# A change to a kernel

A Trainium2 kernel in Tile for eight cores. Each change is traced through the code before it is run; then its result is given, and at the end why.

## The inputs

From the reference program:

~~~python
D_MODEL = 1024
BATCH = 1
SEQ = 1024
DEPTH = 1
CHUNK = 64
Q_BLOCK = 128
SB_HEADS = 8
SB_HEAD_DIM = 64
SB_WIDTH = SB_HEADS * SB_HEAD_DIM
HG_HEADS = 4
HG_HEAD_DIM = 128
HG_WIDTH = HG_HEADS * HG_HEAD_DIM
N_BRANCHES = 2
IN_COLS = 3 * SB_WIDTH + 4 * HG_WIDTH + N_BRANCHES * D_MODEL
N_EXPERTS = 64
TOP_K = 8
N_GROUPS = 8
TOPK_GROUPS = 4
EXPERT_DIM = 256
SHARED_DIM = 256
ROUTED_SCALE = 2.5
DISPATCH_BLOCK = 256
N_MOD = 6
EPS = 1e-6
kernel_name = 'chunk_causal_sb_hgrn2_moe_block'
_drawn_inputs = setup_float32
def setup_float32(seed: int = 0) -> dict:
    key = jax.random.key(0)
    ks = jax.random.split(key, 22)
    f32 = jnp.float32
    L, D = DEPTH, D_MODEL
    def nrm(k, shape, scale):
        return jax.random.normal(k, shape, f32) * scale
    return {
        'x': nrm(ks[0], (BATCH, SEQ, D), 1.0),
        'c': nrm(ks[1], (BATCH, D), 1.0),
        'w_ada': nrm(ks[2], (L, D, N_MOD * D), 0.5 * D ** -0.5),
        'b_ada': nrm(ks[3], (L, N_MOD * D), 0.02),
        'norm1_g': 1.0 + nrm(ks[4], (L, D), 0.02),
        'w_in': nrm(ks[5], (L, D, IN_COLS), D ** -0.5),
        'sb_q_norm_g': 1.0 + nrm(ks[6], (L, SB_HEAD_DIM), 0.02),
        'sb_k_norm_g': 1.0 + nrm(ks[7], (L, SB_HEAD_DIM), 0.02),
        'hg_lb_logits': nrm(ks[8], (DEPTH + 1, HG_WIDTH), 0.1),
        'hg_norm_g': 1.0 + nrm(ks[9], (L, HG_HEAD_DIM), 0.02),
        'w_branch_sb': nrm(ks[10], (L, SB_WIDTH, D), SB_WIDTH ** -0.5),
        'w_branch_hg': nrm(ks[11], (L, HG_WIDTH, D), HG_WIDTH ** -0.5),
        'w_out': nrm(ks[12], (L, D, D), D ** -0.5),
        'norm2_g': 1.0 + nrm(ks[13], (L, D), 0.02),
        'w_router': nrm(ks[14], (L, D, N_EXPERTS), D ** -0.5),
        'router_bias': nrm(ks[15], (L, N_EXPERTS), 0.01),
        'w_e_gate': nrm(ks[16], (L, N_EXPERTS, D, EXPERT_DIM), D ** -0.5),
        'w_e_up': nrm(ks[17], (L, N_EXPERTS, D, EXPERT_DIM), D ** -0.5),
        'w_e_down': nrm(ks[18], (L, N_EXPERTS, EXPERT_DIM, D), EXPERT_DIM ** -0.5),
        'w_s_gate': nrm(ks[19], (L, D, SHARED_DIM), D ** -0.5),
        'w_s_up': nrm(ks[20], (L, D, SHARED_DIM), D ** -0.5),
        'w_s_down': nrm(ks[21], (L, SHARED_DIM, D), SHARED_DIM ** -0.5),
    }
def setup_float32(seed=0):
    import zlib
    import numpy as np
    out = dict(_drawn_inputs(seed))
    spreads = {}
    factors = {'norm1_g': 4.263,
     'sb_q_norm_g': 23.255,
     'sb_k_norm_g': 25.587,
     'hg_lb_logits': 7.787,
     'hg_norm_g': 6.083,
     'norm2_g': 7.397,
     'router_bias': 5.227}
    for name, (base, spread) in spreads.items():
        noise = np.random.default_rng([zlib.crc32(name.encode()), seed]).standard_normal(out[name].shape)
        drawn = base * np.exp(spread * noise) if base else spread * noise
        out[name] = __import__('jax').numpy.asarray(drawn.astype(out[name].dtype))
    for name, factor in factors.items():
        out[name] = (out[name] * factor).astype(out[name].dtype)
    return out
def setup_inputs():
    return {k: jnp.asarray(v).astype(jnp.bfloat16) for k, v in setup_float32(0).items()}
~~~

## The kernel

This version passes the check below. Parts that the changes do not touch are left out, as marked.

~~~python
import concourse.bass as bass
from concourse import mybir
F32 = mybir.dt.float32
BF = mybir.dt.bfloat16
F16 = mybir.dt.float16
AF = mybir.ActivationFunctionType
OP = mybir.AluOpType
AX = mybir.AxisListType
I32 = mybir.dt.int32
NF = 6
NB = 8 + NF
ALL = ("core_a", "core_b", "hbm")
GRP = [list(range(8))]
def input_shard_spec():
    return {
        "w_ada": (None, None, ALL),
        "b_ada": (None, ALL),
    }
def kernel(tc, ins, outs):
    nc = tc.nc
    V, S, G, T, Y = nc.vector, nc.scalar, nc.gpsimd, nc.tensor, nc.sync
    out = outs[0]
# ... lines 23 to 26 left out
    with es:
        cst = es.enter_context(tc.sbuf_pool(name="cst", bufs=1))
        sm = cst.tile([30, 128], BF, name="sm")
# ... lines 30 to 33 left out
        idb = cst.tile([128, 128], BF, name="idb")
        idf = cst.tile([128, 128], F32, name="idf")
        onesf = cst.tile([128, 128], F32, name="onesf")
        G.memset(onesf[:], 1.0)
        G.affine_select(out=idf[:], in_=onesf[:], pattern=[[-1, 128]], compare_op=OP.is_equal, fill=0.0, base=0, channel_multiplier=1)
        G.tensor_copy(idb[:], idf[:])
        mh = cst.tile([128, 16], F32, name="mh")
        G.memset(mh[:], -0.5)
        h2d = nc.dram_tensor("h2d", [1152, 1024], BF)
        accd = nc.dram_tensor("accd", [1152, 1024], BF)
        A1 = cst.tile([128, 8], F32, name="A1")
        A2 = cst.tile([128, 8], F32, name="A2")
        modall = cst.tile([128, 8, 6], F32, name="modall")
        mv = modall[:].rearrange("p r j -> p (r j)")
        smT = cst.tile([128, 32], F32, name="smT")
        r1 = cst.tile([128, 8], F32, name="r1")
        mine_o = cst.tile([128, 8, 128], F32, name="mine_o")
        oall = cst.tile([128, 8, 128], F32, name="oall")
        sgn = cst.tile([128, 512], F32, name="sgn")
        sgm = cst.tile([128, 2048], F32, name="sgm")
        xo = cst.tile([128, 1024], BF, name="xo")
        x1 = cst.tile([128, 1024], F32, name="x1")
        g2B = cst.tile([128, 1024], F32, name="g2B")
        h2T = cst.tile([128, 2, 8, 128], BF, name="h2T")
        h2hi = cst.tile([128, 1024], BF, name="h2hi")
        gates = cst.tile([128, 64], F32, name="gates")
        gall = cst.tile([128, 8, 64], F32, name="gall")
        esM = es.enter_context(contextlib.ExitStack())
        R1 = esM.enter_context(tc.sbuf_pool(name="R1", bufs=1, side="right"))
        wb = R1.tile([128, 8, 1024], BF, name="wb")
        wo = R1.tile([128, 8, 1024], BF, name="wo")
        wr = R1.tile([128, 8, 64], BF, name="wr")
        rbias = R1.tile([128, 64], BF, name="rbias")
        ngb = R1.tile([128, 128], BF, name="ngb")
        g1B = R1.tile([128, 1024], F32, name="g1B")
        A2B = R1.tile([128, 1024], F32, name="A2B")
        s2B = R1.tile([128, 1024], F32, name="s2B")
        esP = es.enter_context(contextlib.ExitStack())
        ps = esP.enter_context(tc.psum_pool(name="ps", bufs=2))
        def bank(nm, tag, bufs=2):
            return ps.tile([128, 512], F32, name=nm, tag=tag, bufs=bufs)
        def bankT(nm):
            return ps.tile([128, 8, 128], BF, name=nm, tag="t", bufs=2)
# ... lines 77 to 80 left out
        hTo = A0.tile([128, 2, 8, 128], BF, name="hTo")
        nat = A0.tile([128, 8, 256], F32, name="nat")
        fT = A0.tile([128, 1024], F32, name="fT")
        hqT = A0.tile([128, 1024], F32, name="hqT")
        lbc = A0.tile([128, 2], F32, name="lbc")
        bT = A0.tile([128, 2], F32, name="bT")
        ggb = A0.tile([128, 2, 64], BF, name="ggb")
        lrow = A0.tile([2, 128], BF, name="lrow")
        tmp = A0.tile([128, 1024], F32, name="tmp")
        fg = A0.tile([128, 1024], F32, name="fg")
        gc = A0.tile([128, 16, 64], F32, name="gc")
        ge = A0.tile([128, 16, 64], F32, name="ge")
        rst = A0.tile([128, 16, 64], BF, name="rst")
        eref = A0.tile([128, 16], F32, name="eref")
        elst = A0.tile([128, 16], F32, name="elst")
        edf = A0.tile([128, 16], F32, name="edf")
        G.memset(rst[:], 1.0)
        G.memset(rst[:, :, 0:1], 0.0)
        Q1 = A0.tile([128, 8, 128], BF, name="Q1")
        K1 = A0.tile([128, 8, 128], BF, name="K1")
        K2 = A0.tile([128, 8, 128], BF, name="K2")
        QT = A0.tile([128, 8, 128], BF, name="QT")
        K1T = A0.tile([128, 8, 128], BF, name="K1T")
        K2T = A0.tile([128, 8, 128], BF, name="K2T")
        vhl = A0.tile([128, 8, 128], BF, name="vhl")
        gg = A0.tile([128, 64], F32, name="gg")
        rs = A0.tile([128, 16], F32, name="rs")
# ... lines 108 to 113 left out
        cm = A0.tile([128, 128], F32, name="cm")
        G.affine_select(out=cm[:], in_=onesf[:], pattern=[[1, 128]], compare_op=OP.is_ge, fill=0.0, base=0, channel_multiplier=-1)
        G.memset(cm[0:64, 64:128], 0.0)
        with contextlib.ExitStack() as e1:
            u1 = e1.enter_context(tc.sbuf_pool(name="u1", bufs=1))
            wada = u1.tile([128, 8, 768], BF, name="wada")
            xa = u1.tile([128, 8, 1024], BF, name="xa")
            wt = u1.tile([128, 8, 256], BF, name="wt")
            sq, sqv = (hTo[:, h].rearrange("p k c -> p (k c)") for h in range(2))
            wt16 = u1.tile([128, 8, 256], F16, name="wt16")
            rB = u1.tile([128, 1024], F32, name="rB")
            xT = u1.tile([128, 8, 1024], BF, name="xT")
            wh = u1.tile([128, 8, 256], BF, name="wh")
            wl = u1.tile([128, 8, 256], BF, name="wl")
            wn = u1.tile([128, 8, 256], BF, name="wn")
# ... lines 129 to 144 left out
            with tc.manual_schedule(engines={mybir.EngineType.PE, mybir.EngineType.Activation, mybir.EngineType.DVE}):
# ... lines 146 to 150 left out
                cs = u1.tile([128, 8], F32, name="cs")
                csh = u1.tile([128, 8, 2], BF, name="csh")
# ... lines 153 to 161 left out
                mmine = u1.tile([128, 6], F32, name="mmine")
# ... lines 163 to 166 left out
                ss = u1.tile([128, 8], F32, name="ss")
                for t in range(8):
# ... lines 169 to 172 left out
                    if t % 4 != 3:
                        V.tensor_tensor_reduce(sqv, xa[:, t, :], xa[:, t, :], 1.0, 0.0, OP.mult, OP.add, ss[:, t:t + 1])
                    else:
                        S.activation(sq, xa[:, t, :], AF.Square, accum_out=ss[:, t:t + 1])
            V.tensor_scalar(r1[:], ss[:], 1.0 / 1024, 1e-6, OP.mult, OP.add)
            G.tensor_tensor(r1[:], r1[:], mh[:, 0:8], OP.pow)
            rhl1 = u1.tile([128, 2, 8], BF, name="rhl1")
            V.tensor_copy(rhl1[:, 0, :], r1[:])
            V.tensor_sub(rhl1[:, 1, :], r1[:], rhl1[:, 0, :])
            for c in range(2):
                prb = bank("prb", "z")
                for t in range(4):
                    for h in range(2):
                        T.matmul(prb[:, t * 128:(t + 1) * 128], lhsT=rhl1[:, h, c * 4 + t:c * 4 + t + 1].to_broadcast([128, 128]), rhs=idb[:], start=h == 0, stop=h == 1)
                S.copy(rB[:, c * 512:(c + 1) * 512], prb[:])
            V.tensor_scalar(A1[:], mv[:, 8:16], 1.0, None, OP.add)
            V.tensor_mul(A1[:], A1[:], smT[:, 8:16])
            sh1_hl = u1.tile([128, 8, 2], BF, name="sh1_hl")
            V.tensor_copy(sh1_hl[:, :, 0], mv[:, 0:8])
            V.tensor_sub(sh1_hl[:, :, 1], mv[:, 0:8], sh1_hl[:, :, 0])
            for k in range(8):
                S.activation(wt16[:, k, :], wt[:, k, :], AF.Copy, scale=A1[:, k:k + 1])
                V.tensor_scalar(wh[:, k, :], wn[:, k, :], A1[:, k:k + 1], None, OP.mult)
                V.scalar_tensor_tensor(wl[:, k, :], in0=wn[:, k, :], scalar=A1[:, k:k + 1], in1=wh[:, k, :], op0=OP.mult, op1=OP.subtract)
            V.tensor_scalar(A2[:], mv[:, 32:40], 1.0, None, OP.add)
            V.tensor_mul(A2[:], A2[:], smT[:, 16:24])
            rhls = []
            rowv = ((g1B, mv[:, 16:24]), (A2B, A2[:]), (s2B, mv[:, 24:32]), (g2B, mv[:, 40:48]))
            for j, (dst, srow) in enumerate(rowv):
                rhl = A0.tile([128, 2, 8], BF, name=f"rhl{j}")
                G.tensor_copy(rhl[:, 0, :], srow)
                G.tensor_sub(rhl[:, 1, :], srow, rhl[:, 0, :])
                rhls.append(rhl)
            lrf = u1.tile([2, 128], F32, name="lrf")
            V.tensor_copy(lrf[:], lrow[:])
            pl = bank("pl", "h")
            T.transpose(pl[:, 0:2], lrf[:], idf[0:2, 0:2])
            ld = u1.tile([128, 1], F32, name="ld")
            ll = u1.tile([128, 2], F32, name="ll")
# ... lines 212 to 218 left out
            for k in range(8):
                for h in range(2):
                    T.matmul(pb[:, 0:256], lhsT=sh1_hl[:, k, h:h + 1].to_broadcast([128, 128]), rhs=wn[:, k, :], start=(k == 0 and h == 0), stop=(k == 7 and h == 1))
            bnat = u1.tile([128, 256], F32, name="bnat")
            S.copy(bnat[:], pb[:, 0:256])
# ... lines 224 to 228 left out
            bt1 = u1.tile([128, 2], F32, name="bt1")
# ... lines 230 to 234 left out
            sso = u1.tile([128, 1], F32, name="sso")
            ro = u1.tile([128, 1], F32, name="ro")
            S.activation(sq, xo[:], AF.Square, accum_out=sso[:])
            V.tensor_scalar(ro[:], sso[:], 1.0 / 1024, 1e-6, OP.mult, OP.add)
            G.tensor_tensor(ro[:], ro[:], mh[:, 0:1], OP.pow)
            pro = bank("pro", "o", 1)
            T.matmul(pro[:, 0:128], lhsT=ro[:].to_broadcast([128, 128]), rhs=idf[:], start=True, stop=True)
            roB = u1.tile([128, 128], F32, name="roB")
            V.tensor_copy(roB[:], pro[:, 0:128])
            V.tensor_mul(xoT, pT[:], roB[:].unsqueeze(1).to_broadcast([128, 8, 128]))
            G.tensor_tensor(xoT, xoT, A1[:].unsqueeze(2).to_broadcast([128, 8, 128]), OP.mult)
            G.tensor_tensor(xoT, xoT, mv[:, 0:8].unsqueeze(2).to_broadcast([128, 8, 128]), OP.add)
            G.tensor_copy(hTo[:, 0], xoT)
            G.tensor_tensor(hTo[:, 1], xoT, hTo[:, 0], OP.subtract)
            for m, dst in ((0, fT), (1, hqT)):
                for c in range(2):
# ... lines 251 to 261 left out
            V.tensor_tensor_scan(gc[:].rearrange("p a b -> p (a b)"), rst[:].rearrange("p a b -> p (a b)"), fg[:], 0.0, OP.mult, OP.add)
            V.tensor_sub(ge[:], gc[:], gc[:, :, 31:32].to_broadcast([128, 16, 64]))
            S.activation(tmp[:], gef, AF.Exp)
            S.activation(fg[:], gef, AF.Exp, scale=-1.0)
# ... lines 266 to 273 left out
            def operands(g):
                a, z = g * 4, g * 4 + 4
                pT = bankT("pT")
                for i in range(4):
                    T.transpose(pT[:, i, :], Q1[:, a + i, :], idb[:])
                    T.transpose(pT[:, 4 + i, :], K1[:, a + i, :], idb[:])
                S.copy(QT[:, a:z, :], pT[:, 0:4, :])
                S.copy(K1T[:, a:z, :], pT[:, 4:8, :])
                pT = bankT("pT")
                for i in range(4):
                    T.transpose(pT[:, i, :], K2[:, a + i, :], idb[:])
                S.copy(K2T[:, a:z, :], pT[:, 0:4, :])
            for t in range(8):
                pn = bank("pn", "h")
                for k in range(8):
                    if k < 7:
                        T.matmul(pn[:, 0:256], lhsT=xT[:, k, t * 128:(t + 1) * 128], rhs=wh[:, k, :], start=k == 0, stop=False)
                    T.matmul(pn[:, 0:256], lhsT=xT[:, k, t * 128:(t + 1) * 128], rhs=wl[:, k, :], start=False, stop=False, skip_group_check=True)
                T.matmul(pn[:, 0:256], lhsT=xT[:, 7, t * 128:(t + 1) * 128], rhs=wh[:, 7, :], start=False, stop=True)
                V.scalar_tensor_tensor(nat[:, t, :], in0=pn[:, 0:256], scalar=r1[:, t:t + 1], in1=bnat[:], op0=OP.mult, op1=OP.add)
                if t == 7:
                    operands(0)
                if t % 4 == 3:
# ... lines 297 to 301 left out
                    G.tensor_tensor(rs[:, 8 * g:8 * g + 8], rs[:, 8 * g:8 * g + 8], mh[:, 0:8], OP.pow)
                    V.tensor_mul(qk[:, a:z], qk[:, a:z], rsv[:, a:z, :].unsqueeze(3).to_broadcast([128, 4, 2, 64]))
                    V.tensor_mul(qk[:, a:z, 1, :], qk[:, a:z, 1, :], gg[:].unsqueeze(1).to_broadcast([128, 4, 64]))
                    S.copy(Q1[:, a:z, 0:64], qk[:, a:z, 0, :])
                    V.tensor_sub(Q1[:, a:z, 64:128], qk[:, a:z, 0, :], Q1[:, a:z, 0:64])
                    kb = qk[:, a:z, 1, :].unsqueeze(2).to_broadcast([128, 4, 2, 64])
                    K1v = K1[:, a:z, :].rearrange("p t (a d) -> p t a d", a=2)
                    S.copy(K1v, kb)
# ... lines 310 to 314 left out
        for ch in range(3):
            wg = u2.tile([128, 8, 512], BF, name="wg", bufs=3)
            Y.dma_start(out=wg[:], in_=ins["w_in"][0][:, 3072 + (ch + 1) % 5 * 512:3584 + (ch + 1) % 5 * 512].rearrange("(k p) c -> p k c", p=128))
            wgs.append(wg)
        st = u2.tile([128, 16, 64], F32, name="st")
        Y.dma_start(out=wb[:, 0:4, :], in_=ins["w_branch_sb"][0].rearrange("(k p) c -> p k c", p=128))
# ... lines 321 to 323 left out
        Y.dma_start(out=wr[:], in_=ins["w_router"][0].rearrange("(k p) c -> p k c", p=128))
        Y.dma_start(out=rbias[:], in_=ins["router_bias"][0:1, :].to_broadcast([128, 64]))
        for t in range(9):
            Y.dma_start(out=accd[t * 128:(t + 1) * 128, :], in_=zb)
        Y.dma_start(out=h2d[1024:1152, :], in_=zb)
        for ch in range(3, 5):
            wg = u2.tile([128, 8, 512], BF, name="wg", bufs=3)
            Y.dma_start(out=wg[:], in_=ins["w_in"][0][:, 3072 + (ch + 1) % 5 * 512:3584 + (ch + 1) % 5 * 512].rearrange("(k p) c -> p k c", p=128))
            wgs.append(wg)
        V.memset(st[:, 0, :], 0.0)
        G.tensor_copy(keA[:, :, 0, :], ke[:].rearrange("p (a h b) -> p a h b", h=2, b=32)[:, :, 0, :])
# ... lines 335 to 339 left out
        def gate_mm(i):
            ch, m = divmod(i, 16)
            if m == 0:
                gpl.append(bank("pg", "z") if ch < 1 else bank("pg", "g", 1))
            pg, k, h = gpl[ch], m // 2, m % 2
            T.matmul(pg[:], lhsT=hTo[:, h, k, :], rhs=wgs[ch][:, k, :], start=m == 0, stop=m == 15)
            if m == 15 and ch == 4:
                sg = u2.tile([128, 512], F32, name="sg")
                S.activation(sg[:], pg[:], AF.Sigmoid)
                V.tensor_mul(sgn[:], pg[:], sg[:])
                sg3 = sgn[:].rearrange("p (h d) -> p h d", d=128)
                G.tensor_tensor(sg3, sg3, ngb[:].unsqueeze(1).to_broadcast([128, 4, 128]), OP.mult)
            elif m == 15:
                S.activation(sgm[:, ch * 512:(ch + 1) * 512], pg[:], AF.Sigmoid)
        def att1(b):
            n = 128 * (b + 1)
            kap = u2.tile([128, 1024], F32, name="kap", bufs=2)
            Pb = u2.tile([128, 1025], F32, name="Pb", bufs=2)
            ab = u2.tile([128, 1024], BF, name="ab", bufs=2)
            for c0 in range(0, n, 512):
                w = min(512, n - c0)
                pz = bank("pz", "z")
                T.matmul(pz[:, 0:w], lhsT=QT[:, b, :], rhs=K1T[:].rearrange("p t c -> p (t c)")[:, c0:c0 + w], start=True, stop=False)
                T.matmul(pz[:, 0:w], lhsT=QT[:, b, :], rhs=K2T[:].rearrange("p t c -> p (t c)")[:, c0:c0 + w], start=False, stop=True)
                S.activation(kap[:, c0:c0 + w], pz[:, 0:w], AF.Sigmoid, scale=-0.125)
            G.affine_select(out=kap[:, n - 128:n], in_=kap[:, n - 128:n], pattern=[[-1, 128]], compare_op=OP.is_gt, fill=1.0, base=0, channel_multiplier=1)
# ... lines 366 to 370 left out
        def att2(b):
            ab = kaps[b]
            pa = bankT("pT")
            for t in range(b + 1):
                T.transpose(pa[:, t, :], ab[:, t * 128:(t + 1) * 128], idb[:])
            aT = u2.tile([128, 8, 128], BF, name="aT", bufs=2)
            S.copy(aT[:, 0:b + 1, :], pa[:, 0:b + 1, :])
            return aT
        def att3(b, aT):
            po = bank("po", "o", 1)
            for t in range(b + 1):
                T.matmul(po[:, 0:128], lhsT=aT[:, t, :], rhs=vhl[:, t, :], start=t == 0, stop=t == b)
            olo = u2.tile([128, 64], F32, name="olo", bufs=2)
            S.copy(olo[:], po[:, 64:128])
            V.tensor_add(mine_o[:, b, 0:64], po[:, 0:64], olo[:])
        def hg1(b):
            sl = slice(b * 128, (b + 1) * 128)
            ph = bank("ph", "h")
            T.transpose(ph[:, 0:128], ke[:, sl], idf[:])
            kn = u2.tile([128, 128], F32, name="kn", bufs=2)
            S.copy(kn[:], ph[:, 0:128])
            phs[b] = ph, kn
        def hg2(b):
            sl = slice(b * 128, (b + 1) * 128)
            ph, kn = phs[b]
            T.matmul(ph[:, 128:256], lhsT=kn[:], rhs=ib[:, b, :], start=True, stop=True)
            kv = u2.tile([128, 2, 64], F32, name="kv", bufs=2)
            V.tensor_mul(kv[:], ph[:, 128:256].rearrange("p (a b) -> p a b", b=64), edf[:, 2 * b:2 * b + 2].unsqueeze(2).to_broadcast([128, 2, 64]))
            for i in range(2):
                nn = 2 * b + i
                if nn < 15:
                    V.scalar_tensor_tensor(st[:, nn + 1, :], in0=st[:, nn, :], scalar=elst[:, nn:nn + 1], in1=kv[:, i, :], op0=OP.mult, op1=OP.add)
            sp = u2.tile([128, 2, 64], F32, name="sp", bufs=2)
            V.tensor_mul(sp[:], st[:, 2 * b:2 * b + 2, :], eref[:, 2 * b:2 * b + 2].unsqueeze(2).to_broadcast([128, 2, 64]))
            pcv = ph[:, 256:384].rearrange("p (a h b) -> p h a b", h=2, b=32)
            qev = qe[:, sl].rearrange("p (a h b) -> p h a b", h=2, b=32)
            T.matmul(pcv[:, 0], lhsT=keAf[:, sl], rhs=qev[:, 0], start=True, stop=True)
            T.matmul(pcv[:, 1], lhsT=ke[:, sl], rhs=qev[:, 1], start=True, stop=True)
            sct = u2.tile([128, 128], F32, name="sct", bufs=2)
            V.tensor_mul(sct[:], ph[:, 256:384], cm[:])
            phs[b] = ph, sct, sp
        def hg3(b):
            sl = slice(b * 128, (b + 1) * 128)
            ph, sct, sp = phs[b]
            T.matmul(ph[:, 384:512], lhsT=sct[:], rhs=nat[:, b, 128:192].unsqueeze(1).to_broadcast([128, 2, 64]), start=True, stop=False)
            T.matmul(ph[:, 384:512], lhsT=qe[:, sl], rhs=sp[:].rearrange("p a b -> p (a b)"), start=False, stop=True)
            S.copy(mine_o[0:64, b, 64:128], ph[0:64, 384:448])
            S.copy(mine_o[64:128, b, 64:128], ph[64:128, 448:512])
        for i in range(16):
            gate_mm(i)
        if True:
            for b in range(9):
                if b == 2:
                    ordered.__exit__(None, None, None)
                if b < 8:
                    hg1(b)
# ... lines 427 to 430 left out
                if b < 8:
# ... lines 432 to 438 left out
                    if b == 2:
                        operands(1)
                else:
                    att3(b - 1, aT)
        def rows(i):
            j, c = divmod(i, 2)
            pr = bank("pr", "z")
            for k in range(4):
                for h in range(2):
                    T.matmul(pr[:, k * 128:(k + 1) * 128], lhsT=rhls[j][:, h, c * 4 + k:c * 4 + k + 1].to_broadcast([128, 128]), rhs=idb[:], start=h == 0, stop=h == 1)
            S.copy(rowv[j][0][:, c * 512:(c + 1) * 512], pr[:])
        for i in range(8):
# ... lines 451 to 455 left out
        X = es.enter_context(tc.sbuf_pool(name="X", bufs=1, reuse_waits="tile"))
        weg = X.tile([128, 8, 8, 2, 256], BF, name="weg")
        wed = X.tile([128, 8, 2, 1024], BF, name="wed")
# ... lines 459 to 462 left out
        och = u5.tile([128, 512], F32, name="och")
        V.tensor_mul(och[:].rearrange("p (r d) -> p r d", d=64), ohg, ohg)
        def wg_of(slot):
            return weg[:, slot] if slot < 8 else xw["g"][:]
        def wd_of(slot):
            return wed[:, slot] if slot < 8 else xw["d"][:]
        xw = {}
        def load_piece(i, slot, er):
            if i < 2:
                Y.dma_start(out=wg_of(slot)[:, :, i, :], in_=ins[("w_e_gate", "w_e_up")[i]][0, bass.ds(er, 1)].rearrange("e (k p) c -> p (e k) c", p=128))
            else:
                Y.dma_start(out=wd_of(slot), in_=ins["w_e_down"][0, bass.ds(er, 1)].rearrange("e (k p) c -> p (e k) c", p=128))
        def load_weights(slot, er):
            for i in range(3):
                load_piece(i, slot, er)
        def hold_piece(eng, i, slot, src):
            eng.tensor_copy(wg_of(slot)[0:1, 0, i, 0:1] if i < 2 else wd_of(slot)[0:1, 0, 0:1], src)
        def load_expert(e, src):
            for i in range(3):
                hold_piece(G, i, e, src)
            load_weights(e, pid * 8 + e)
        for e in range(5):
            load_expert(e, oall[0:1, 0, 0:1])
        rs4 = u5.tile([128, 4], F32, name="rs4")
        V.tensor_reduce(rs4[:], och[:].rearrange("p (h d) -> p h d", d=128), axis=AX.X, op=OP.add)
# ... lines 488 to 491 left out
        hl = u5.tile([128, 2, 2, 512], BF, name="hl")
        def hilo_T(half, src, dst):
            as_src = lambda ap: ap.rearrange("p (r d) -> p r d", d=64) if len(src.shape) == 3 else ap
            S.copy(as_src(hl[:, half, 0, :]), src)
            V.tensor_sub(as_src(hl[:, half, 1, :]), src, as_src(hl[:, half, 0, :]))
            pT = bankT("pT")
            for h in range(2):
                for k in range(4):
                    T.transpose(pT[:, h * 4 + k, :], hl[:, half, h, k * 128:(k + 1) * 128], idb[:])
            for h in range(2):
                (S.copy if h else V.tensor_copy)(dst[:, h, half * 4:half * 4 + 4, :], pT[:, h * 4:h * 4 + 4, :])
        oT = u5.tile([128, 2, 8, 128], BF, name="oT")
        mT = u5.tile([128, 2, 8, 128], BF, name="mT")
        m1 = u5.tile([128, 1024], F32, name="m1")
        m2 = u5.tile([128, 1024], F32, name="m2")
# ... lines 507 to 526 left out
        Y.dma_start(out=wsd, in_=ins["w_s_down"][0].rearrange("(k p) c -> p k c", p=128))
        load_expert(5, oall[0:1, 0, 0:1])
        pouts = [bank("pout", "o", 1), bank("pout2", "g", 1)]
        for kh, c in ((0, 0), (0, 1), (1, 0), (1, 1)):
# ... lines 531 to 533 left out
        ss2 = u5.tile([128, 2], F32, name="ss2")
        for c in range(2):
            cs_ = slice(c * 512, (c + 1) * 512)
            V.tensor_mul(x1[:, cs_], pouts[c][:], g1B[:, cs_])
            V.tensor_add(x1[:, cs_], x1[:, cs_], xo[:, cs_])
            S.activation(m2[:, cs_], x1[:, cs_], AF.Square, accum_out=ss2[:, c:c + 1])
        r2 = u5.tile([128, 1], F32, name="r2")
        V.tensor_add(r2[:], ss2[:, 0:1], ss2[:, 1:2])
# ... lines 542 to 544 left out
        for c in range(2):
            cs_ = slice(c * 512, (c + 1) * 512)
            V.scalar_tensor_tensor(h2[:, cs_], in0=x1[:, cs_], scalar=r2[:, 0:1], in1=A2B[:, cs_], op0=OP.mult, op1=OP.mult)
            V.tensor_add(h2[:, cs_], h2[:, cs_], s2B[:, cs_])
            (V.tensor_copy if c else S.copy)(h2hi[:, cs_], h2[:, cs_])
        with tc.collective(replica_groups=GRP, shared_outs=[gall[:], h2d[:, :]], sems=2) as cc:
            n1 = cc.remote_dma_broadcast_einops(h2d[0:1024, :], h2hi[:], remote_sem=cc.sems[0], repeat="R p f -> S (R p) f")
# ... lines 552 to 565 left out
            sc = u5.tile([128, 64], F32, name="sc")
            S.activation(sc[:], pl, AF.Sigmoid)
            ch = u5.tile([128, 64], F32, name="ch")
            V.tensor_add(ch[:], sc[:], rbias[:])
            m8 = u5.tile([128, 8, 8], F32, name="m8")
            for g in range(8):
                V.max(m8[:, g, :], ch[:, g * 8:(g + 1) * 8])
            gs = u5.tile([128, 8], F32, name="gs")
            V.tensor_add(gs[:], m8[:, :, 0], m8[:, :, 1])
            tri = u5.tile([128, 8, 8], F32, name="tri")
            G.affine_select(out=tri[:], in_=onesf[:, 0:64].rearrange("p (a b) -> p a b", b=8), pattern=[[1, 8], [-1, 8]], compare_op=OP.is_gt, fill=0.0, base=0, channel_multiplier=0)
            cgt = u5.tile([128, 8, 8], F32, name="cgt")
            ceq = u5.tile([128, 8, 8], F32, name="ceq")
            ga = gs[:].unsqueeze(2).to_broadcast([128, 8, 8])
            gb = gs[:].unsqueeze(1).to_broadcast([128, 8, 8])
            V.tensor_tensor(cgt[:], gb, ga, OP.is_gt)
            V.tensor_tensor(ceq[:], gb, ga, OP.is_equal)
            V.tensor_mul(ceq[:], ceq[:], tri[:])
            V.tensor_add(cgt[:], cgt[:], ceq[:])
            rank = u5.tile([128, 8], F32, name="rank")
            V.tensor_reduce(rank[:], cgt[:], axis=AX.X, op=OP.add)
            gm = u5.tile([128, 8], F32, name="gm")
            V.tensor_scalar(gm[:], rank[:], 3.5, None, OP.is_lt)
            gp = u5.tile([128, 8], F32, name="gp")
            V.tensor_scalar(gp[:], gm[:], 1e30, -1e30, OP.mult, OP.add)
            mc = u5.tile([128, 8, 8], F32, name="mc")
            chv = ch[:].rearrange("p (a b) -> p a b", b=8)
            V.tensor_mul(mc[:], chv, gm[:].unsqueeze(2).to_broadcast([128, 8, 8]))
            V.tensor_add(mc[:], mc[:], gp[:].unsqueeze(2).to_broadcast([128, 8, 8]))
            mcf = mc[:].rearrange("p a b -> p (a b)")
            t8 = u5.tile([128, 8], F32, name="t8")
            V.max(t8[:], mcf)
            mr = u5.tile([128, 64], F32, name="mr")
            V.match_replace(mr[:], t8[:], mcf, 3e30)
            sel = u5.tile([128, 64], F32, name="sel")
            V.tensor_scalar(sel[:], mr[:], 2e30, None, OP.is_gt)
            wsel = u5.tile([128, 64], F32, name="wsel")
            V.tensor_mul(wsel[:], sel[:], sc[:])
            wsum = u5.tile([128, 1], F32, name="wsum")
            V.tensor_reduce(wsum[:], wsel[:], axis=AX.X, op=OP.add)
            wrc = u5.tile([128, 1], F32, name="wrc")
# ... lines 607 to 633 left out
        with contextlib.ExitStack() as e7:
            u7 = e7.enter_context(tc.sbuf_pool(name="u7", bufs=1, side="right", reuse_waits="tile"))
            ps = e7.enter_context(tc.psum_pool(name="ps7", bufs=1))
            i128 = u7.tile([128, 128], F16, name="i128")
            G.iota(i128[:], pattern=[[1, 128]], base=0, channel_multiplier=0, allow_small_or_imprecise_dtypes=True)
            i64 = u7.tile([128, 8, 8], F32, name="i64")
            G.iota(i64[:], pattern=[[8, 8], [1, 8]], base=0, channel_multiplier=0, allow_small_or_imprecise_dtypes=True)
            tokid = u7.tile([128, 8], F32, name="tokid")
            G.iota(tokid[:], pattern=[[128, 8]], base=1, channel_multiplier=1, allow_small_or_imprecise_dtypes=True)
            dump = u7.tile([128, 1], F32, name="dump")
            G.iota(dump[:], pattern=[[0, 1]], base=1025, channel_multiplier=1, allow_small_or_imprecise_dtypes=True)
            cj = u7.tile([128, 8], F32, name="cj")
            G.iota(cj[:], pattern=[[128, 8]], base=0, channel_multiplier=0, allow_small_or_imprecise_dtypes=True)
            triS = u7.tile([128, 128], BF, name="triS")
            onesb = u7.tile([128, 128], BF, name="onesb")
            V.tensor_copy(onesb[:], onesf[:])
            G.affine_select(out=triS[:], in_=onesb[:], pattern=[[1, 128]], compare_op=OP.is_gt, fill=0.0, base=0, channel_multiplier=-1)
            rst8 = u7.tile([128, 8, 8], F32, name="rst8")
            G.memset(rst8[:], 1.0)
            G.memset(rst8[:, :, 0:1], 0.0)
            def positions(name, n, gm_, base):
                gf = gm_.rearrange("p e t -> p (e t)")
                Mb = u7.tile([128, n * 8], BF, name=name + "_Mb")
                V.tensor_scalar(Mb[:], gf, 0.0, None, OP.is_gt)
                pp = ps.tile([128, 2, n * 8], F32, name=name + "_pp", tag="a", bufs=2)
                T.matmul(pp[:, 1, :], lhsT=onesb[:], rhs=Mb[:], start=True, stop=True)
                T.matmul(pp[:, 0, :], lhsT=triS[:], rhs=Mb[:], start=True, stop=True)
                rv = u7.tile([128, n * 8, 2], F16, name=name + "_rv")
                G.tensor_tensor(rv[:, :, 0].rearrange("p (e t) -> p e t", t=8), Mb[:].rearrange("p (e t) -> p e t", t=8), tokid[:].unsqueeze(1).to_broadcast([128, n, 8]), OP.mult)
                G.tensor_copy(rv[:, :, 1], gf)
                tot = u7.tile([128, n * 8], F32, name=name + "_tot")
                V.tensor_copy(tot[:], pp[:, 1, :])
                inc = u7.tile([128, n * 8], F32, name=name + "_inc")
                V.tensor_tensor_scan(inc[:], rst8[:, 0:n, :].rearrange("p e t -> p (e t)"), tot[:], 0.0, OP.mult, OP.add)
                sl = u7.tile([128, n * 8], F32, name=name + "_sl")
                V.tensor_sub(sl[:], inc[:], tot[:])
                V.tensor_add(sl[:], sl[:], pp[:, 0, :])
                if base is not None:
                    slv = sl[:].rearrange("p (e t) -> p e t", t=8)
                    V.tensor_sub(slv, slv, base.unsqueeze(2).to_broadcast([128, n, 8]))
                V.tensor_scalar(sl[:], sl[:], 255.0, -128.0, OP.min, OP.max)
                nsl = u7.tile([128, n * 8], F32, name=name + "_nsl")
                G.tensor_scalar(nsl[:], sl[:], -1.0, None, OP.mult)
                return sl, nsl, rv
            def index(q, sl, nsl, rv, act):
                oh = u7.tile([128, 8, 128], F16, name="oh", bufs=3)
                for t in range(8):
                    j = q * 8 + t
                    if act:
                        S.activation(oh[:, t, :], i128[:], AF.Square, bias=nsl[:, j:j + 1])
                    else:
                        V.tensor_scalar(oh[:, t, :], i128[:], sl[:, j:j + 1], None, OP.is_equal)
                if act:
                    S.activation(oh[:], oh[:], AF.Relu, bias=1.0, scale=-1.0)
                pi = ps.tile([128, 2], F32, name="pi", tag="a", bufs=2)
                for t in range(8):
                    T.matmul(pi[:], lhsT=oh[:, t, :], rhs=rv[:, q * 8 + t, :], start=t == 0, stop=t == 7)
                gsl = u7.tile([128, 1], F32, name="gsl", bufs=10)
                V.tensor_copy(gsl[:], pi[:, 1:2])
                emp = u7.tile([128, 1], F32, name="emp", bufs=2)
                V.tensor_scalar(emp[:], pi[:, 0:1], 0.5, None, OP.is_lt)
                V.scalar_tensor_tensor(emp[:], in0=emp[:], scalar=dump[:, 0:1], in1=pi[:, 0:1], op0=OP.mult, op1=OP.add)
                idx = u7.tile([128, 1], I32, name="idx", bufs=14)
                V.tensor_scalar(idx[:], emp[:], -1.0, None, OP.add)
                xg = u7.tile([128, 1024], BF, name="xg", bufs=10)
                G.indirect_dma_start(out=xg[:], out_offset=None, in_=h2d[:, :], in_offset=bass.IndirectOffsetOnAxis(ap=idx[:, 0:1], axis=0))
                return gsl, idx, xg
            def up(er, xg, gsl):
                pT = ps.tile([128, 8, 128], BF, name="pT", tag="t", bufs=2)
                for k in range(8):
                    T.transpose(pT[:, k, :], xg[:, k * 128:(k + 1) * 128], idb[:])
                xgT = u7.tile([128, 8, 128], BF, name="xgT", bufs=2)
                V.tensor_copy(xgT[:], pT[:])
                pg = ps.tile([128, 512], F32, name="pg", tag="g", bufs=2)
                for k in range(8):
                    T.matmul(pg[:], lhsT=xgT[:, k, :], rhs=wg_of(er)[:, k, :, :].rearrange("p a c -> p (a c)"), start=k == 0, stop=k == 7)
                sg = u7.tile([128, 256], F32, name="sg", bufs=2)
                S.activation(sg[:], pg[:, 0:256], AF.Sigmoid)
                sg2 = u7.tile([128, 256], F32, name="sg2", bufs=2)
                V.scalar_tensor_tensor(sg2[:], in0=sg[:], scalar=gsl[:, 0:1], in1=pg[:, 0:256], op0=OP.mult, op1=OP.mult)
                ac = u7.tile([128, 256], BF, name="ac", bufs=2)
                V.tensor_mul(ac[:], sg2[:], pg[:, 256:512])
                return ac
            def down(er, ac, idx):
                pA = ps.tile([128, 2, 128], BF, name="pA", tag="a", bufs=2)
                for k in range(2):
                    T.transpose(pA[:, k, :], ac[:, k * 128:(k + 1) * 128], idb[:])
                aT = u7.tile([128, 2, 128], BF, name="aT", bufs=2)
                S.copy(aT[:], pA[:])
                pd = ps.tile([128, 1024], F32, name="pd", tag="d", bufs=1)
                for c in range(2):
                    for k in range(2):
                        T.matmul(pd[:, c * 512:(c + 1) * 512], lhsT=aT[:, k, :], rhs=wd_of(er)[:, k, c * 512:(c + 1) * 512], start=k == 0, stop=k == 1)
                y = u7.tile([128, 1024], BF, name="y", bufs=4)
                S.copy(y[:, 0:512], pd[:, 0:512])
                V.tensor_copy(y[:, 512:1024], pd[:, 512:1024])
                G.indirect_dma_start(out=accd[:, :], out_offset=bass.IndirectOffsetOnAxis(ap=idx[:, 0:1], axis=0), in_=y[:], in_offset=None, compute_op=OP.add)
            gme = u7.tile([128, 8, 8], F32, name="gme")
            V.tensor_copy(gme[:].rearrange("p e t -> p t e"), gall[:, :, bass.ds(nc.vector.partition_id() * 8, 8)])
            home = positions("h", 8, gme[:], None)
            load_expert(6, gme[0:1, 0, 0:1])
            nx = u7.tile([64, 1], BF, name="nx")
            bi = u7.tile([64, 1], F32, name="bi")
            xq = u7.tile([128, 8], F32, name="xq")
            V.tensor_copy(xq[:], i64[:, :, bass.ds(nc.vector.partition_id(), 1)].rearrange("p q c -> p (q c)"))
            triI = u7.tile([64, 64], BF, name="triI")
            G.affine_select(out=triI[:], in_=onesb[0:64, 0:64], pattern=[[1, 64]], compare_op=OP.is_ge, fill=0.0, base=0, channel_multiplier=-1)
            def count_blocks():
                Mall = u7.tile([128, 8, 64], BF, name="Mall")
                G.tensor_scalar(Mall[:], gall[:], 0.0, None, OP.is_gt)
                pc = ps.tile([64, 2], F32, name="pc", tag="a", bufs=2)
                for t in range(8):
                    T.matmul(pc[:, 0:1], lhsT=Mall[:, t, :], rhs=onesb[:, 0:1], start=t == 0, stop=t == 7)
                cnt = u7.tile([64, 1], F32, name="cnt")
                V.tensor_copy(cnt[:], pc[:, 0:1])
                nbc = u7.tile([64, 7], F32, name="nbc")
                V.tensor_scalar(nbc[:], cj[0:64, 1:8], cnt[:, 0:1], None, OP.is_lt)
                nxf = u7.tile([64, 1], F32, name="nxf")
                V.tensor_reduce(nxf[:], nbc[:], axis=AX.X, op=OP.add)
                V.tensor_copy(nx[:], nxf[:])
                pb = ps.tile([64, 1], F32, name="pb", tag="a", bufs=2)
                T.matmul(pb[:], lhsT=triI[:], rhs=nx[:], start=True, stop=True)
                V.tensor_copy(bi[:], pb[:])
            def blocks(name, n, x):
                lt = u7.tile([64, 2 * n + 1], BF, name=name + "_lt")
                V.tensor_scalar(lt[:, 0:n], x[0:64, :], bi[:, 0:1], None, OP.is_ge)
                V.tensor_mul(lt[:, n:2 * n], lt[:, 0:n], nx[:].to_broadcast([64, n]))
                V.tensor_copy(lt[:, 2 * n:], nx[:])
                pl = ps.tile([128, 2 * n + 1], F32, name=name + "_pl", tag="a", bufs=2)
                T.matmul(pl[:], lhsT=onesb[0:64, :], rhs=lt[:], start=True, stop=True)
                ex = u7.tile([128, 2 * n + 1], F32, name=name + "_ex")
                V.tensor_copy(ex[:], pl[:])
                exi = u7.tile([128, n], I32, name=name + "_exi")
                V.tensor_scalar(exi[:], ex[:, 0:n], 63.0, None, OP.min)
                ok = u7.tile([128, n], F32, name=name + "_ok")
                V.tensor_scalar(ok[:], ex[:, 0:n], 63.5, None, OP.is_lt)
                first = u7.tile([128, n], F32, name=name + "_first")
                V.tensor_sub(first[:], x, ex[:, n:2 * n])
                V.tensor_scalar(first[:], first[:], 128.0, 128.0, OP.mult, OP.add)
                return exi, ok, first, ex[:, 2 * n:]
            def columns(name, n, exi, ok):
                gq = u7.tile([128, n, 8], F32, name=name + "_gq")
                for q in range(n):
                    ev = nc.gpsimd.value_load(exi[0:1, q:q + 1], min_val=0, max_val=63)
                    G.tensor_scalar(gq[:, q, :], gall[:, :, bass.ds(ev, 1)].rearrange("p t e -> p (t e)"), ok[:, q:q + 1], None, OP.mult)
                return gq
            xw["g"] = u7.tile([128, 8, 2, 256], BF, name="xwg")
            xw["d"] = u7.tile([128, 2, 1024], BF, name="xwd")
            ready = [index(q, *home, q % 2 == 1) for q in range(2)]
            count_blocks()
            exi, ok, first, tot_x = blocks("f", NF, xq[:, 0:NF])
            evs = [nc.sync.value_load(exi[0:1, q:q + 1], min_val=0, max_val=63) for q in range(NF)]
            ready += [index(q, *home, q % 2 == 1) for q in range(2, 5)]
            load_expert(7, ready[2][0][0:1, 0:1])
            pend = None
            for b in range(NB):
                slot = b if b < 8 else (b - 9) % 9
                gsl, idx, xg = ready[b]
                ac = up(slot, xg, gsl)
                if pend is not None:
                    down(*pend)
                pend = (slot, ac, idx)
                if b == 0:
                    for n in (5, 6):
                        ready.append(index(n, *home, n == 5))
                        hold_piece(V, n - 5, 8, ready[n][0][0:1, 0:1])
                        load_piece(n - 5, 8, evs[0])
                if b == 1:
                    ready.append(index(7, *home, True))
                    hold_piece(V, 2, 8, ready[7][0][0:1, 0:1])
                    load_piece(2, 8, evs[0])
                    fx = positions("f", NF, columns("f", NF, exi, ok)[:], first[:])
                if b >= 2:
                    for n in range(3 * (b - 2) // 2, min(3 * (b - 1) // 2, 3 * (NF - 1))):
                        q, i = divmod(n, 3)
                        hold_piece(V, i, q, ac[0:1, 0:1])
                        load_piece(i, q, evs[q + 1])
                if 2 <= b < 5:
                    ready += [index(2 * b - 4, *fx, False), index(2 * b - 3, *fx, True)]
                if b == 9:
                    nqf = u7.tile([128, 8], F32, name="nqf")
                    V.tensor_scalar(nqf[:], i64[:, :, 0], tot_x, None, OP.is_lt)
                    nq1 = u7.tile([128, 1], F32, name="nq1")
                    V.tensor_reduce(nq1[:], nqf[:], axis=AX.X, op=OP.add)
                    nqi = u7.tile([128, 1], I32, name="nqi")
                    V.tensor_copy(nqi[:], nq1[:])
                    nbt = nc.values_load(nqi[0:1, 0:1], min_val=0, max_val=8)
            down(*pend)
            with tc.If(nbt > NF):
                with tc.For_i(NF, nbt, 1) as i:
                    x1q = u7.tile([128, 1], F32, name="x1q")
                    V.tensor_copy(x1q[:], i64[:].rearrange("p q c -> p (q c)")[:, bass.ds(i * 8 + pid, 1)])
                    exi1, ok1, first1, _ = blocks("g", 1, x1q[:])
                    load_weights(0, nc.sync.value_load(exi1[0:1, 0:1], min_val=0, max_val=63))
                    one = positions("g", 1, columns("g", 1, exi1, ok1)[:], first1[:])
                    gsl, idx, xg = index(0, *one, False)
                    down(0, up(0, xg, gsl), idx)
        le = es.enter_context(tc.sbuf_pool(name="le", bufs=1, reuse_waits="tile"))
        pe = es.enter_context(tc.psum_pool(name="pe", bufs=2, reuse_waits="tile"))
        NP = 4
        W = 1024 // NP
        red = [le.tile([128, 8, W], BF, name=f"red{c}") for c in range(NP)]
        fin = [le.tile([128, W], BF, name=f"fin{c}") for c in range(NP)]
        fall = [le.tile([128, 8, W], BF, name=f"fall{c}") for c in range(NP)]
        with tc.collective(replica_groups=GRP, shared_outs=[t[:] for t in red + fall], shared_ins=[accd[0:1024, :]], sems=2 * NP) as cc:
            ns = [cc.remote_dma_broadcast_einops(red[c][:], accd[0:1024, c * W:(c + 1) * W], remote_sem=cc.sems[c], rearrange="R (S p) f -> S p R f") for c in range(NP)]
            fs = []
            for c in range(NP):
                cs_ = slice(c * W, (c + 1) * W)
                cc.wait_inc(cc.sems[c], ns[c], acquire=[red[c][:]])
                pr = pe.tile([128, W], F32, name="prr")
                T.matmul(pr[:], lhsT=idb[:], rhs=shb[:, cs_], start=True, stop=False)
                for r in range(8):
                    T.matmul(pr[:], lhsT=idb[:], rhs=red[c][:, r, :], start=False, stop=r == 7)
                acc = le.tile([128, W], F32, name=f"acc{c}")
                V.tensor_mul(acc[:], pr[:], g2B[:, cs_])
                V.tensor_add(fin[c][:], acc[:], x1[:, cs_])
                fs.append(cc.remote_dma_broadcast_einops(fall[c][:], fin[c][:], remote_sem=cc.sems[NP + c], repeat="R p f -> S p R f"))
            for c in range(NP):
                cc.wait_inc(cc.sems[NP + c], fs[c], acquire=[fall[c][:]])
        for c in range(NP):
            (S if c % 2 else Y).dma_start(out=out[0, :, c * W:(c + 1) * W].rearrange("(r p) f -> p r f", p=128), in_=fall[c][:])
~~~

## The check

Each version is built for the chip and then run in the instruction-level simulator with its race detector on. The run must end, and the outputs must be finite and agree with the reference within bounds. A version can fail by a data race, a semaphore race, a deadlock, NaN or inf, wrong values, a read of memory that it has not written, or a refusal by the build. The simulator fills memory that was never written with NaN and refuses most reads of bytes that still belong to an earlier tile. Tile gives a tile its slot at its first write; tiles of one tag take their slots in the order in which the code first writes them, while other ready work may be reordered; a deadlock over slots is found when the kernel is built. The race detector takes semaphore waits and drains, with what follows from them, as order. Queue order serves between TensorE's matmuls and transposes, except in the row-tile case below; on another engine it does not order a compute instruction's write after an earlier compute instruction's read, whatever the distance. It also counts as data races, when nothing orders them, two engines on one PSUM bank and 32-partition quadrant, reads included; two matmuls from different row tiles of one tiling mode into one bank and quadrant; and two Pool instructions in which different Q7 cores both read or both write the same 16 partitions, the cores being counted from each operand's start partition. A wait on an engine's compute instruction covers its earlier compute instructions. Most reads of SBUF or PSUM bytes last written under another tensor's name are refused, padding included.

## Change 1, to the kernel above

~~~diff
--- before.py
+++ after.py
@@ -677,7 +677,9 @@
                 return sl, nsl, rv
             def index(q, sl, nsl, rv, act):
                 oh = u7.tile([128, 8, 128], F16, name="oh", bufs=3)
-                for t in range(8):
+                if act is None:
+                    G.tensor_tensor(oh[:], i128[:].unsqueeze(1).to_broadcast([128, 8, 128]), sl[:, q * 8:q * 8 + 8].unsqueeze(2).to_broadcast([128, 8, 128]), OP.is_equal)
+                for t in range(8 if act is not None else 0):
                     j = q * 8 + t
                     if act:
                         S.activation(oh[:, t, :], i128[:], AF.Square, bias=nsl[:, j:j + 1])
@@ -731,7 +733,6 @@
             gme = u7.tile([128, 8, 8], F32, name="gme")
             V.tensor_copy(gme[:].rearrange("p e t -> p t e"), gall[:, :, bass.ds(nc.vector.partition_id() * 8, 8)])
             home = positions("h", 8, gme[:], None)
-            load_expert(6, gme[0:1, 0, 0:1])
             nx = u7.tile([64, 1], BF, name="nx")
             bi = u7.tile([64, 1], F32, name="bi")
             xq = u7.tile([128, 8], F32, name="xq")
@@ -783,8 +784,9 @@
             count_blocks()
             exi, ok, first, tot_x = blocks("f", NF, xq[:, 0:NF])
             evs = [nc.sync.value_load(exi[0:1, q:q + 1], min_val=0, max_val=63) for q in range(NF)]
+            load_expert(6, ready[1][0][0:1, 0:1])
             ready += [index(q, *home, q % 2 == 1) for q in range(2, 5)]
-            load_expert(7, ready[2][0][0:1, 0:1])
+            load_expert(7, ready[3][0][0:1, 0:1])
             pend = None
             for b in range(NB):
                 slot = b if b < 8 else (b - 9) % 9
@@ -795,7 +797,7 @@
                 pend = (slot, ac, idx)
                 if b == 0:
                     for n in (5, 6):
-                        ready.append(index(n, *home, n == 5))
+                        ready.append(index(n, *home, True if n == 5 else None))
                         hold_piece(V, n - 5, 8, ready[n][0][0:1, 0:1])
                         load_piece(n - 5, 8, evs[0])
                 if b == 1:
@@ -803,8 +805,8 @@
                     hold_piece(V, 2, 8, ready[7][0][0:1, 0:1])
                     load_piece(2, 8, evs[0])
                     fx = positions("f", NF, columns("f", NF, exi, ok)[:], first[:])
-                if b >= 2:
-                    for n in range(3 * (b - 2) // 2, min(3 * (b - 1) // 2, 3 * (NF - 1))):
+                if b >= 1:
+                    for n in range(3 * (b - 1) // 2, min(3 * b // 2, 3 * (NF - 1))):
                         q, i = divmod(n, 3)
                         hold_piece(V, i, q, ac[0:1, 0:1])
                         load_piece(i, q, evs[q + 1])
~~~

### Trace

1. Hunks in order.
 - `index`: a third value of `act`, None, writes all of `oh` [128,8,128] F16 (tag `oh`, bufs=3) with one `G.tensor_tensor` and empties the per-`t` loop.
 - The `load_expert(6, gme[...])` before `count_blocks` goes. It wrote `weg[:, 6]` and `wed[:, 6]`.
 - `load_expert(6, ready[1][0][0:1, 0:1])` is added after the `evs` loads; expert 7 is now held by `ready[3]` instead of `ready[2]`.
 - At b == 0, n = 6 passes None (before: False); n = 5 stays True.
 - The refill of slots 0 to 4 starts at b = 1, with `range(3 * (b - 1) // 2, min(3 * b // 2, 15))`.
 No tag, shape or PSUM tile is added.

2. Control flow with None. `range(8 if act is not None else 0)` gives 0 trips, so neither the Square nor the per-column compare is emitted. The later `if act:` is false for None, so the Relu is skipped too. Other callers pass booleans: `q % 2 == 1`, `True`, `False`; those run eight trips as before. The eight matmuls that read `oh[:, t, :]` run in every case, and the one Pool instruction writes all eight planes. No byte of `oh` is left unwritten.

3. Operands of the Pool instruction. Inputs are `i128` F16 [128,128] unsqueezed at 1, and `sl[:, 48:56]` F32 for q = 6, unsqueezed at 2. Both broadcast to [128,8,128], matching the output. All are SBUF, so the Trainium skill's ban on GpSimd access to PSUM is not touched. Step-0 inner broadcast on Pool appears in `A1[:].unsqueeze(2).to_broadcast([128, 8, 128])`, and mixed input dtypes in the `rv` product of `Mb` BF with `tokid` F32 into F16. Is `is_equal` legal for a Pool `tensor_tensor`? `is_equal` on Pool appears as an `affine_select` compare and `is_gt` as a `tensor_scalar`; this exact form is nowhere printed. The Trainium skill does not say which comparison ops that instruction takes. A small doubt remains here.

4. Values. `sl` holds integers clipped to [-128, 255]; `i128` holds 0 to 127, exact in F16. The GPSIMD page of the Trainium skill says the ordinary elementwise path computes in fp32, so equality is exact and yields 1.0 or 0.0. Plane t compares against column 48 + t, which is `j = q * 8 + t` of the old loop, and `rv[:, q * 8 + t, :]` pairs with the same t. The result equals the old VectorE branch.

5. Ordering around the Pool instruction. `sl` is last written by the VectorE clip and `i128` by the iota; Tile waits on both. If the `oh` slots come free in order, this one comes from a tile three back (the q = 3 one), whose readers are TensorE matmuls and whose writers are ScalarE; the slot is released on all its accessors. Q7 cores: output and both inputs start at partition 0, so core k serves partitions 16k to 16k+15 on every operand. The neighbours on Pool, the gather's issue and the holds at partition 0, use no shifted start. No two cores meet on one group.

6. The moved expert 6. Does its hold source exist? `ready` has two entries then, so `ready[1][0]` is the second `gsl` [128,1] F32, written by `V.tensor_copy(gsl[:], pi[:, 1:2])`. `load_expert` uses Pool to copy one element into three places of slot 6, then SP issues three DMAs covering them; Tile orders the DMA after the hold, as overlapping writes. For expert 7, `ready[3]` exists since the list then has five entries. Neither hold reads PSUM.

7. First reads of slots 6 and 7 come at `up(6)` with b = 6 and `up(7)` with b = 7, later in the code than both loads, so the data is tracked. The removed hold was also a reader of `gme`; `positions` still reads it after `V.tensor_copy(gme...)`, so nothing else hung on that line. The added reader of `gsl` 1 or 3 only adds a release condition: gsl has bufs=10, so if its slots come free in order, the twelfth tile takes slot 1 back, in `ready += [index(...)]` at b = 3. The hold precedes that by far, and so does `up(1)`. For slot 3 the fourteenth tile, at b = 4, comes after `up(3)`. No cycle.

8. SP queue. The `value_load` calls wait on `exi`, which needs `blocks` and `count_blocks`; these need no weight of slot 6. The DMAs for 6 now come after those loads in the code, and Pool's hold waits for index 1, whose own Pool gather is not downstream of it. Each of these waits points backward in program order. No deadlock.

9. Refill loop by hand.
 - b = 1: range(0, 1) → n = 0: q 0, i 0, slot 0 gate piece, `evs[1]`.
 - b = 2: range(1, 3) → slot 0 up piece and down piece.
 - b = 3: range(3, 4) → slot 1 gate.
 - b = 4: range(4, 6) → slot 1 up, down.
 - b = 9: range(12, 13) → slot 4 gate.
 - b = 10: range(13, 15) → slot 4 up, down, `evs[5]`.
 - b = 11: range(15, 15), empty; b = 12 is range(16, 15) and b = 13 range(18, 15), empty too.
 All 15 pieces occur once; `evs` has six entries, indices 1 to 5 used.

10. Is a piece replaced before its old weights are read? Slot 0's gate at b = 1 follows `up(0)` at b = 0; the hold is emitted after `up(1)` and waits on the TensorE reads of that slot. Slot 0's down piece at b = 2 follows `down(*pend)` for block 0, which is called in b = 1. Slot 1's gate at b = 3 follows `up(1)`; its down piece at b = 4 follows `down` of block 1 at b = 2. Slot 4's gate at b = 9 is well past b = 4. This closes on the call order.

11. Is each refilled slot ready at its use? `slot = (b - 9) % 9` gives 8 at b = 8, 0 at b = 9, 1 at b = 10, 4 at b = 13. Slot q is complete by b = 2(q+1), and used at b = 9 + q: slot 4 complete at b = 10, used at 13. Expert `evs[q + 1]` matches extra block q + 1, since block 8 uses `evs[0]` in slot 8. At b = 1 the slot 8 down load is issued first, then slot 0; distinct bytes. The `hold_piece(V, ...)` source `ac[0:1, 0:1]` is BF from the same iteration and written.

12. Weighing. The refill counts, hold sources and compare values close. The riskiest new access is the overwrite of slot 0 at b = 1, closed by `up(0)` being emitted at b = 0 and tracked by Tile. The only residual doubt is the Pool's acceptance of `is_equal` in `tensor_tensor`, with nothing against it. The forecast is that the version passes.

Verdict before the run: it passes the check (chance of passing: 87 in 100).

### Result

The version was refused by the build.

~~~text
AssertionError: tensor_tensor on nc.gpsimd: is_equal with in0 dt.float16, in1 dt.float32 and out dt.float16 has no Pool-engine datapath: with a floating-point out the Pool engine runs only pow, or add, subtract and mult on floating-point inputs (neuron-cc: NCC_IBIR766 "the Pool engine only supports pow/add/subtract/mult for float TensorTensor", or NCC_IXCG966 / NCC_IXCG083 when in0 is a 32- or 64-bit integer); use nc.vector.tensor_tensor
~~~

## Trying a fix

Step 3 raised this as a small doubt. The message's is_equal, in0 float16, in1 float32 and out float16 are `i128`, `sl` and `oh` in `G.tensor_tensor`. To keep the one-hot on Pool, a permitted subtract comes first, then a Pool `tensor_scalar` compares with 0.0.

~~~diff
--- before.py
+++ after.py
@@ -679,5 +679,6 @@
                 oh = u7.tile([128, 8, 128], F16, name="oh", bufs=3)
                 if act is None:
-                    G.tensor_tensor(oh[:], i128[:].unsqueeze(1).to_broadcast([128, 8, 128]), sl[:, q * 8:q * 8 + 8].unsqueeze(2).to_broadcast([128, 8, 128]), OP.is_equal)
+                    G.tensor_tensor(oh[:], i128[:].unsqueeze(1).to_broadcast([128, 8, 128]), sl[:, q * 8:q * 8 + 8].unsqueeze(2).to_broadcast([128, 8, 128]), OP.subtract)
+                    G.tensor_scalar(oh[:], oh[:], 0.0, None, OP.is_equal)
                 for t in range(8 if act is not None else 0):
                     j = q * 8 + t
~~~

Subtract is on the message's list. The differences are integers from -255 to 255, exact in F16, so only true matches are 0.0 and become 1.0. Both instructions start at partition 0, and Tile orders the second after the first. No tile is added. The risk is `is_equal` in a Pool `tensor_scalar`, where the printed code shows `is_gt`, or a fault in the moved loads that the refusal hid; both look small. Chance of passing: 86 in 100.

The patched version passed the check.

The run confirms that Pool takes the subtract and `G.tensor_scalar` with `OP.is_equal` in these dtypes, and that the version as a whole agrees with the reference; it was not run on a chip. The patch cures the fault. It gives up only the single Pool instruction: `oh` is written, then read and rewritten. The moved loads and the earlier refills passed with it but were not tested alone.

## Why change 1 failed

The deciding rule is the builder's own: a Pool `tensor_tensor` with a floating-point output runs only pow, or add, subtract and mult on floating-point inputs. Before the change `index(n, *home, n == 5)` passed False for n = 6, so the compare ran on VectorE as `V.tensor_scalar(..., OP.is_equal)` and the rule was never met.

On a chip. The build refuses this version, so no program exists and nothing reaches a chip.

The trace in hindsight. Step 3 asked the deciding question, "Is `is_equal` legal for a Pool `tensor_tensor`?", and left it as a small doubt, with only `affine_select` with `is_equal` and `tensor_scalar` with `is_gt` set beside it. Those are different instructions, and the runs show that the difference matters: Pool takes `is_equal` in the `tensor_scalar` of the patched version and is refused it in `tensor_tensor`.

The printed two-tensor Pool operations are `OP.pow`, `OP.mult`, `OP.add`, `OP.subtract` and `tensor_sub`, all arithmetic. The printed two-tensor compares run on VectorE, as in `V.tensor_tensor(ceq[:], gb, ga, OP.is_equal)`. That pattern was a warning, though not the rule itself. Step 12 then wrote "with nothing against it", which treats a missing rule as permission.

Step 7 counted the ring correctly: `ready` holds eight entries after b = 1, ten after b = 2 and twelve after b = 3, so the twelfth `gsl` does come at b = 3 and the fourteenth at b = 4. Step 4's values were sound, but the refused build never computed them.

To carry over. When elementwise work is moved to Pool as a `tensor_tensor` with a floating-point output, check the operation itself: the builder takes only pow, or add, subtract and mult on floating-point inputs, and a compare seen there in `affine_select` or `tensor_scalar` is no evidence for it.
